# A change to a kernel

A Trainium2 kernel in raw Bass. Each change is traced through the code before it is run; then its result is given, and at the end why.

## The inputs

From the reference program:

~~~python
D_MODEL = 1024
BATCH = 1
SEQ = 256
DEPTH = 2
GRID_W = 64
CTX_LEN = 256
NA_HEAD_DIM = 64
NA_HEADS = (D_MODEL // 2) // NA_HEAD_DIM
NA_WIDTH = NA_HEADS * NA_HEAD_DIM
NA_KH = 8
NA_KW = 16
ML_HEAD_DIM = 128
ML_HEADS = (D_MODEL // 2) // ML_HEAD_DIM
ML_WIDTH = ML_HEADS * ML_HEAD_DIM
ML_CHUNK = 128
ML_GATE_CAP = 15.0
AB_IN_WIDTH = 3 * NA_WIDTH + 4 * ML_WIDTH + 4 * ML_HEADS
RW_HEAD_DIM = 64
RW_HEADS = D_MODEL // RW_HEAD_DIM
RW_DECAY_LORA = 64
RW_AAA_LORA = 64
RW_GATE_LORA = 160
RW_GN_EPS = 64e-5
D_FF = 4 * D_MODEL
ROPE_BASE = 10000.0
NORM_EPS = 1e-6
N_EVEN = (DEPTH + 1) // 2
N_ODD = DEPTH // 2
BLOCK = 128
D_FF_2 = 2816
EPS = 1e-6
SB_HEADS = 8
SB_HEAD_DIM = 64
SB_WIDTH = SB_HEADS * SB_HEAD_DIM
SG_GROUPS = 8
SG_GROUP_DIM = 64
SG_WIDTH = SG_GROUPS * SG_GROUP_DIM
SG_CHUNK = 128
EVEN_IN = 3 * SB_WIDTH + 2 * SG_WIDTH
EVEN_MIX = SB_WIDTH + SG_WIDTH
MLA_HEADS = 16
MLA_NOPE = 64
MLA_ROPE = 32
MLA_QK = MLA_NOPE + MLA_ROPE
MLA_V = 64
MLA_Q_LORA = 512
def setup_inputs(seed=0):
    out = dict(first_inputs(seed))
    for name, value in second_inputs(seed + 1).items():
        if name != "x":
            out[name + "_2"] = value
    return out
def setup_inputs(seed=0):
    import zlib
    import numpy as np
    out = dict(_drawn_inputs(seed))
    spreads = {}
    factors = {'na_q_norm': 8.0,
     'na_k_norm': 8.0,
     'na_rpb': 8.0,
     'ml_head_norm': 8.0,
     'rw_w1': 8.0,
     'rw_w2': 8.0,
     'rw_a0': 7.715,
     'rw_lnx_w': 6.427,
     'rw_lnx_b': 8.0,
     'ffn_pre_norm_2': 5.851,
     'mix_norm_2': 4.069,
     'sgu_ln_gain_2': 8.0,
     'sgu_ln_bias_2': 8.0,
     'mla_q_lora_gain_2': 8.0,
     'mla_kv_lora_gain_2': 8.0,
     'mla_q_gain_2': 8.0,
     'mla_k_gain_2': 8.0,
     'xmem_norm_2': 8.0,
     'xmem_mem_norm_2': 8.0,
     'xmem_q_gain_2': 8.0,
     'xmem_k_gain_2': 8.0,
     'ffn_post_norm_2': 7.003}
    for name, (base, spread) in spreads.items():
        noise = np.random.default_rng([zlib.crc32(name.encode()), seed]).standard_normal(out[name].shape)
        drawn = base * np.exp(spread * noise) if base else spread * noise
        out[name] = jnp.asarray(drawn.astype(out[name].dtype))
    for name, factor in factors.items():
        out[name] = (out[name] * factor).astype(out[name].dtype)
    return out
~~~

## The kernel

This version passes the check below. Parts that the changes do not touch are left out, as marked.

~~~python
# ... lines 1 to 4 stand in the diff
ALU = mybir.AluOpType
ACT = mybir.ActivationFunctionType
F32 = mybir.dt.float32
F32R = mybir.dt.float32r
I32 = mybir.dt.int32
AX = mybir.AxisListType
P = 128
T = 256
D = 1024
KT = D // P
RING = 3
# ... lines 16 to 23 left out
def constant_blocks():
    p = np.arange(P)[:, None]
    f = np.arange(P)[None, :]
    s64, t64 = np.arange(P)[:, None] % C, np.arange(C)[None, :]
    col, key = np.arange(P)[:, None] % GRID_W, np.arange(GRID_W)[None, :]
# ... lines 29 to 34 stand in the diff
        "window_add": np.where((key >= start) & (key < start + 16), 0.0, NEG),
        "st_fwd": p <= f,
# ... lines 37 to 40 left out
        "ones": np.ones((P, 64)),
    }
    one = np.ones((P, C))
# ... lines 44 to 62 left out
    at, out = 0, {}
# ... lines 64 to 67 left out
ROWS_A, ROWS_B = {}, {}
# ... lines 69 to 81 left out
    def wait_ge(self, sem, value):
        if self.passed.get(sem.name, 0) < value:
            self.eng.wait_ge(sem, value)
            self.passed[sem.name] = value
def bidir_dual_stack(nc, a, out, scratch_mod, scratch_rpb, noted):
    const_at, n_const = constant_columns()
    with ExitStack() as ctx:
        def sb(name, shape, dt=F32):
            return ctx.enter_context(nc.sbuf_tensor(name, shape, dt))
        sems, count, now, stages, own, tiles = {}, {}, {}, {}, {}, {}
        def sem(name):
            if name not in sems:
                sems[name] = ctx.enter_context(nc.semaphore(name))
            return sems[name]
        def stage(side, name):
            stages[side.name] = name
# ... lines 98 to 102 left out
        def up(side, event=None):
            name = f"{stages[side.name]}_by_{side.name}"
            own[side.name] = (add(name, 1, event), count[name])
            return own[side.name][0], 1
        def landing(event):
            return add("landed_" + str(event).replace(" ", "_"), 16, ("dma", event))
        def latest(side):
            return own[side.name]
        def when(event):
            if noted is None:
                return sem("uncounted"), 1
            name, value = noted[event]
            return sem(name), value
        def also(event, same):
            now[event] = now[same]
        def bank(b, tile):
            last, tiles[b] = tiles.get(b), tile
            return (sem("setup_by_pe"), 0) if last is None else when(("read", last))
        x = sb("x", [P, 2, D])
        cx = sb("cx", [P, 2, D])
# ... lines 123 to 125 left out
        colB = sb("colB", [P, P])
        modcol = sb("modcol", [P, 2, 96])
        adab = sb("adab", [P, 512])
        stat = sb("stat", [P, 256])
# ... lines 130 to 132 left out
        ARENA = 23588
        with ExitStack() as same_place:
            hT = same_place.enter_context(nc.sbuf_tensor("hT", [P, KT, 2 * T], F32))
            ring = same_place.enter_context(nc.sbuf_tensor("ring", [P, RING, SLAB], F32))
            arena = same_place.enter_context(nc.sbuf_tensor("arena", [P, ARENA], F32))
# ... lines 138 to 142 left out
        psum = ctx.enter_context(nc.psum_tensor("psum", [P, 8, 512], F32))
        def cst(name, n=P):
            at, w = const_at[name]
            return const[0:n, at:at + w]
        def area(at, *shape, rounded=False):
            n = int(np.prod(shape))
            v = (arena_parts if rounded else arena)[:, at:at + n]
            if len(shape) == 1:
                return v
            names = "abcde"[:len(shape)]
            return v.rearrange(f"p ({' '.join(names)}) -> p {' '.join(names)}",
                               **{k: s for k, s in zip(names[1:], shape[1:])})
        ident = cst("ident")
        slabs = []
        def plan(name, w, nk, n0, nn, k0=0, at=0):
# ... lines 158 to 202 left out
        for layer in range(2):
# ... lines 204 to 217 left out
        slab_at = {name: i for i, (name, _) in enumerate(slabs)}
        def slab(pe, name):
            i = slab_at[name]
            pe.wait_ge(*when(("slab", i)))
            return ring[:, i % RING, :].rearrange("p (k n) -> p k n", k=8)
# ... lines 223 to 240 left out
        for key, names, n in (("mlp0", mlp_slabs("mlp0"), 1), ("mlp0c", mlp_slabs("mlp0c"), 1),
                              ("mlp1", mlp_slabs("mlp1"), 1), ("pre0", ffn_slabs("pre0"), 1), ("sbg", sbg_slabs, 1),
                              ("mem0", mem_slabs(0), 1), ("post0", ffn_slabs("post0"), 1),
                              ("pre1", ffn_slabs("pre1"), 1), ("mem1", mem_slabs(1), 1),
                              ("post1", ffn_slabs("post1"), 1)):
# ... lines 246 to 301 left out
                            ins.then_inc(*up(pe, (name, "full", n, tiles[t])))
                    if k0 + nk == kt:
                        ins.then_inc(*up(pe, (name, "full", n, tiles[1])))
                        also(("used", slab_at[w]), (name, "full", n, tiles[1]))
# ... lines 306 to 315 left out
        def norm_act(act, key, src, needs=()):
# ... lines 317 to 358 left out
        PLUS = {"L0m": (0, 0, 3), "C0m": (0, 1, 3), "L1a": (1, 0, 0), "C1a": (1, 1, 0), "L1m": (1, 0, 3)}
# ... lines 360 to 396 left out
        def norm_tile_dve(dve, key, t):
            stage(dve, "norm")
            s = norm_stat(None, key)
            if key in PLUS and t == 0:
                layer, v, i = PLUS[key]
# ... lines 402 to 422 left out
        def norm_out_act(act, key):
            stage(act, "norm")
            scale, shift, dest = norm_form(key)
# ... lines 426 to 445 left out
        def norm_out_dve(dve, key):
            stage(dve, "norm")
            scale, shift, dest = norm_form(key)
# ... lines 449 to 541 left out
        def rows_pe(pe, name, lhs, tiles, kt, n_total, banks, needs=(), only=None, each=None):
# ... lines 543 to 546 left out
            for n in range(0, n_total, 512):
# ... lines 548 to 552 left out
                for k0 in range(0, kt, 8):
                    s = slab(pe, (name, n // 512, k0 // 8))
                    nk = min(8, kt - k0)
                    for t, tile in enumerate(tiles):
                        if k0 == 0:
                            pe.wait_ge(*bank(where[t], (name, n // 512, tile)))
                        for k in range(nk):
                            if each is not None:
                                pe.wait_ge(*when((each, k0 + k)))
# ... lines 562 to 564 left out
                            ins.then_inc(*up(pe, (name, "full", n // 512, tile)))
                    if k0 + nk == kt:
                        ins.then_inc(*up(pe, (name, "full", n // 512, tiles[-1])))
                        also(("used", slab_at[(name, n // 512, k0 // 8)]), (name, "full", n // 512, tiles[-1]))
                    else:
                        ins.then_inc(*up(pe, ("used", slab_at[(name, n // 512, k0 // 8)])))
# ... lines 571 to 578 stand in the diff
            nc.sync.dma_start(const[:, 0:n], a["const"][:, 0:n])\
                .then_inc(landing("const"), 16)
            nc.sync.dma_start(sc[0:ROWS_A["rows"], 0, 0:P], a["vec_a"])\
                .then_inc(landing("vec_a"), 16)
            nc.sync.dma_start(sc[0:ROWS_B["rows"], 1, 0:P], a["vec_b"])\
                .then_inc(landing("vec_b"), 16)
        def const_sp(sp):
            n = const_at["headones"][0]
# ... lines 587 to 603 stand in the diff
            pool.wait_ge(*latest(pool))
            nc.gpsimd.memset(epsc[:, 0:1], EPS).then_inc(*up(pool))
            pool.wait_ge(*latest(pool))
            pool.wait_ge(*when("pad zero"))
            nc.gpsimd.dma_start(pad.rearrange("p (a c) -> p a c", a=1)[:, :, 48:79], bass.AP(tensor=a["na_rpb"].tensor, offset=4 * 31,
                              ap=[[31, 7], [15 * 31, 8], [1, 31]]))\
                .then_inc(landing("rpb"), 16)
            nc.gpsimd.dma_start(gbc[:, 0:96], a["mla_q_gain_2"][0].partition_broadcast(P))\
                .then_inc(landing("q_gain"), 16)
# ... lines 613 to 617 left out
        def bias_pool(pool):
# ... lines 619 to 624 left out
            for r in range(4):
                qt, r2 = divmod(r, 2)
                nc.gpsimd.dma_start(nab[64 * r2:64 * r2 + 64, qt, :, :, :].rearrange("p a b c -> p (a b) c"), bass.AP(tensor=scratch_rpb.tensor, offset=(3 - r) * 8 * 64 * 127 + 63,
                                  ap=[[126, 64], [64 * 127, 32], [1, 64]]))\
                    .then_inc(landing("bias"), 16)
            pool.wait_ge(*when(("dma", "bias")))
            pool.wait_ge(*when(("dma", "const rest")))
            nc.gpsimd.tensor_tensor(
                nab.rearrange("p a b c d -> p (a b c) d"),
# ... lines 634 to 639 stand in the diff
                pe.wait_ge(*when(("dma", ev)))
                pe.wait_ge(*bank(i, ("vec", i)))
                n = rows["rows"]
                nc.tensor.transpose(psum[:, i, 0:n], sc[0:n, i, 0:P], ident[0:n, 0:n]).then_inc(*up(pe, ("vec", "turned", i)))
        def setup_dve(dve):
            for i, (col, rows) in enumerate(((colA, ROWS_A), (colB, ROWS_B))):
                dve.wait_ge(*when(("vec", "turned", i)))
                n = rows["rows"]
                nc.vector.tensor_copy(col[:, 0:n], psum[:, i, 0:n]).then_inc(*up(dve, ("read", ("vec", i))))
                dve.wait_ge(*latest(dve))
        def setup_act(act):
# ... lines 651 to 681 stand in the diff
            for _ in range(n):
                next(queue, None)
            stage(pe, held)
        def ada_rows_act(act, part):
# ... lines 686 to 703 stand in the diff
            dve.wait_ge(*when(("mod", "turned", part)))
            src = psum[:, b, 0:8 * ns].rearrange("p (j i v) -> p v i j", j=4, v=2)
            for v in range(2):
                at = 48 * v + 4 * n0
                ins = nc.vector.tensor_copy(modcol[:, layer, at:at + 4 * ns].rearrange("p (i j) -> p i j", j=4), src[:, v])
                ins.then_inc(*up(dve, ("read", ("mod", part)) if v else None))
            dve.wait_ge(*latest(dve))
# ... lines 711 to 717 stand in the diff
                    .then_inc(landing(f"mod {part}"), 16)
        def mcol(layer, vec, kind):
            at = 48 * vec + 8 * kind
            return modcol[:, layer, at:at + 8]
        def gate_load(pool, tag, dst, layer, vec, kind):
            nc.gpsimd.dma_start(dst, scratch_mod[layer, vec, kind * D:(kind + 1) * D].partition_broadcast(P))\
                .then_inc(landing(tag), 16)
# ... lines 725 to 770 left out
        def ab_in_pe(pe):
            stage(pe, "ab")
            for i, n in enumerate(AB_ORDER):
                for h in range(1 if n == 7 else 2):
                    pe.wait_ge(*when(("ab low", n, h)))
                    high, low = ab_high_at(n, h), ab_low(n, h)
# ... lines 777 to 804 left out
        def ab_out_act(act, i):
# ... lines 806 to 808 left out
            for t in range(4):
                act.wait_ge(*when(("ab_in", "full", n, 3 if name == "so" else t)))
                src = psum[:, t + 4 * ((i + 1) % 2), :]
                event = ("read", ("ab_in", n, t))
                if name == "so":
                    ins = nc.scalar.activation(so[:, t, :], src, ACT.Sigmoid)
                elif name == "kb":
                    ins = nc.scalar.activation(kb[:, t, :], src, ACT.Copy, scale=128 ** -0.5)
                elif name == "vb":
                    ins = nc.scalar.copy(vb[:, t, :, 0:128], src.rearrange("p (h d) -> p h d", h=4))
                else:
                    ins = nc.scalar.copy({"qa": qa, "ka": ka, "va": va, "qb": qb}[name][:, t, :], src)
                ins.then_inc(*up(act, event))
        def ab_in_act(act):
            for n in range(7):
                if n == 5:
# ... lines 825 to 830 stand in the diff
                if n < 6:
                    ab_high_act(act, n + 1, 1)
# ... lines 833 to 851 left out
                nc.vector.tensor_reduce(stat[:, 16 + 8 * i:24 + 8 * i], sq, AX.X, ALU.add).then_inc(*up(dve, ("qk", "squares", i)))
# ... lines 853 to 885 left out
                nc.gpsimd.tensor_tensor(r, r, half[:, 0:8], ALU.pow).then_inc(*up(pool, ("qk", "rstd", i)))
# ... lines 887 to 901 left out
        def att_pe(pe, key, units, needs=(), queue=None, each=0):
            stage(pe, "att")
            for event in needs:
                pe.wait_ge(*when(event))
            def scores(i):
                u = units[i]
                pe.wait_ge(*bank(i % 2, (key, "s", i)))
                n = len(u["qk"])
                for j, (l, r) in enumerate(u["qk"]):
                    ins = nc.tensor.matmul(psum[:, i % 2, 0:u["keys"]], l, r, start=(j == 0), stop=(j == n - 1))
                ins.then_inc(*up(pe, (key, "scores", i)))
            def turn(i):
                u = units[i]
                pe.wait_ge(*when((key, "probs", i)))
                pe.wait_ge(*bank(2 + i % 2, (key, "t", i)))
                for k in range(u["keys"] // P):
                    ins = nc.tensor.transpose(psum[:, 2 + i % 2, P * k:P * k + P], sc2[:, i % 2, P * k:P * k + P], ident)
                ins.then_inc(*up(pe, (key, "turned", i)))
            def values(i):
                u = units[i]
                pe.wait_ge(*when((key, "probsT", i)))
                pe.wait_ge(*bank(4 + i % 2, (key, "o", i)))
                nk = u["keys"] // P
                for j, (vs, part) in enumerate(u["v"]):
                    for k in range(nk):
                        v = vs(k)
                        w = v.shape[-1]
                        ins = nc.tensor.matmul(psum[part:part + w, 4 + i % 2, P * j:P * j + P], v,
                                               sc[:, 4 + i % 2, P * k:P * k + P], start=(k == 0), stop=(k == nk - 1))
                ins.then_inc(*up(pe, (key, "out", i)))
# ... lines 932 to 939 stand in the diff
                n, s, b = u["keys"], sc[:, i % 2, :], psum[:, i % 2, :]
                dve.wait_ge(*when((key, "scores", i)))
                if i == 0:
                    for event in after_first:
                        dve.wait_ge(*when(event))
                m = stat[:, 96 + 2 * (i % 4):97 + 2 * (i % 4)]
                nm = stat[:, 97 + 2 * (i % 4):98 + 2 * (i % 4)]
                if u["bias"] is None:
# ... lines 948 to 968 left out
            def normalise(i):
# ... lines 970 to 975 left out
                if i >= 2:
                    dve.wait_ge(*when((key, "turned", i - 2)))
                nc.vector.tensor_scalar(sc2[:, i % 2, 0:n], sc[:, 2 + i % 2, 0:n], ri, None, ALU.mult).then_inc(*up(dve, (key, "probs", i)))
                dve.wait_ge(*latest(dve))
            for step, i in unit_tick(len(units), maximum, normalise):
                step(i)
# ... lines 982 to 993 stand in the diff
            def exponent(i):
                u = units[i]
                n = u["keys"]
                act.wait_ge(*when((key, "max", i)))
                nm = stat[:, 97 + 2 * (i % 4):98 + 2 * (i % 4)]
                if i >= 2:
                    act.wait_ge(*when((key, "probs", i - 2)))
                src = psum[:, i % 2, 0:n] if u["bias"] is None else sc[:, i % 2, 0:n]
                nc.scalar.activation(sc[:, 2 + i % 2, 0:n], src, ACT.Exp, bias=nm,
                                            scale=scale if u["bias"] is None else 1.0,
# ... lines 1004 to 1013 stand in the diff
            n = units[i]["keys"]
            act.wait_ge(*when((key, "turned", i)))
            if i >= 2:
                act.wait_ge(*when((key, "out", i - 2)))
            nc.scalar.copy(sc[:, 4 + i % 2, 0:n], psum[:, 2 + i % 2, 0:n]).then_inc(*up(act, (key, "probsT", i)))
            also(("read", (key, "t", i)), (key, "probsT", i))
        out_high = area(8192, 8, 256, rounded=True)
        out_parts = (out_high, hT_parts)
        def out_high_act(act, name, k, n):
            held = stages[act.name]
# ... lines 1024 to 1029 left out
        def out_low_dve(dve, name, k, n=1):
            held = stages[dve.name]
# ... lines 1032 to 1047 left out
        def na_units():
            us = []
            for h in range(8):
                for qt in range(2):
                    r, f = head_rows(h), h // 2
                    us.append(dict(keys=512, qk=[(qaT[r, f, P * qt:P * qt + P], kaT[r, f, :])],
                                   bias=[(256, nab[:, qt, :, h, :]), (256, None)],
# ... lines 1055 to 1057 left out
        def ctx_units():
            us = []
            for h in range(8):
                for qt in range(2):
                    r, f = head_rows(h), h // 2
                    us.append(dict(keys=256, qk=[(qaT[r, f, 256 + P * qt:256 + P * qt + P], kaT[r, f, 256:512])],
                                   bias=None, v=[(lambda k, h=h: va[:, 2 + k, 64 * h:64 * h + 64], r.start)],
                                   dst=[hT[r, f, 256 + P * qt:256 + P * qt + P]]))
            return us
        na, cxa = na_units(), ctx_units()
# ... lines 1068 to 1090 left out
        def gates_act(act):
# ... lines 1092 to 1095 left out
            for g in range(4):
                rows = slice(32 * g, 32 * g + 4)
                nc.scalar.activation(capped[g], psum[rows, 4, :], ACT.Tanh, bias=stat[rows, 204:205],
                                            scale=1 / 15.0).then_inc(*up(act, ("read", "gates") if g == 3 else None))
# ... lines 1100 to 1119 left out
        def decay_dve(dve):
# ... lines 1121 to 1136 left out
            for j in range(4):
                for z in range(2):
                    t = ORDER[z][j]
                    s = slice(P * t, P * t + P)
                    last = P * t + (127 if z == 0 else 0)
# ... lines 1142 to 1182 left out
            nc.vector.tensor_copy(sc2[:, 2, 0:160], psum[:, 1, 0:160]).then_inc(*up(dve, ("read", "gate columns")))
# ... lines 1184 to 1209 left out
        def mlT_pe(pe):
            stage(pe, "mlT")
            pe.wait_ge(*when(("roped", 1)))
            for event in [("read", ("ab_in", n, t)) for n in (3, 4) for t in range(4)]:
                pe.wait_ge(*when(event))
            for i in range(8):
                pe.wait_ge(*bank(4 + i % 4, ("mlT", i)))
                for h in range(4):
                    ins = nc.tensor.transpose(psum[:, 4 + i % 4, P * h:P * h + P],
                                              (qb, kb)[i % 2][:, i // 2, P * h:P * h + P], ident)
                ins.then_inc(*up(pe, ("mlT", "full", i)))
# ... lines 1221 to 1226 stand in the diff
                                      psum[:, 4 + i % 4, :].rearrange("p (f t) -> p f t", f=4)).then_inc(*up(act, ("read", ("mlT", i))))
        def ml_pe(pe, queue):
            stage(pe, "ml")
            pe.wait_ge(*when(("read", ("mlT", 7))))
            pe.wait_ge(*when("v ones"))
            sel = cst("select4").rearrange("p (h m) -> p h m", h=4)
            for h in range(4):
                pe.wait_ge(*bank(1, ("ml", "S", h)))
                for t in range(4):
# ... lines 1236 to 1242 stand in the diff
                for j in range(4):
                    for z in range(2):
                        t = ORDER[z][j]
                        i = 4 * h + j
                        b = 4 + z + 2 * (j % 2)
                        s = slice(P * t, P * t + P)
                        pe.wait_ge(*bank(b, ("ml", "P", i, z)))
                        if j == 0:
                            pe.wait_ge(*when(("ml", "W", h, z)))
                            pe.wait_ge(*when(("ml", "K", h, z)))
                        nc.tensor.matmul(psum[:, b, 0:129], mlW[:, z, s], vb[:, t, h, :], start=True, stop=True)
# ... lines 1254 to 1260 stand in the diff
                for z in range(2):
# ... lines 1262 to 1267 stand in the diff
            for half_ in range(2):
                ab_out_high_act(act, 0, half_)
        def ml_pool(pool):
            stage(pool, "ml")
            pool.wait_ge(*when("v ones"))
            pool.wait_ge(*when(("read", "gate columns")))
            pool.wait_ge(*when(("roped", 1)))
            for h in range(4):
                for z in range(2):
                    if h:
                        pool.wait_ge(*when(("ml", "P full", 4 * h - 1, z)))
                    for t in range(4):
# ... lines 1280 to 1285 stand in the diff
            for h in range(4):
                for z in range(2):
                    dve.wait_ge(*when(("ml", "M full", h, z)))
                    for t in range(4):
                        nc.vector.tensor_scalar(mlD[:, z, P * t:P * t + P], psum[:, 2 + z, P * t:P * t + P],
                                                       mlc[:, 0, z, t, h:h + 1], 0.0, ALU.subtract, ALU.max).then_inc(*up(dve, ("ml", "D", h, z)))
                    also(("read", ("ml", "M", h, z)), ("ml", "D", h, z))
# ... lines 1293 to 1322 left out
                        nc.vector.tensor_tensor(y, psum[:, b, 0:129], y, ALU.add).then_inc(*up(dve, ("read", ("ml", "P", i, z))))
# ... lines 1324 to 1368 left out
        def merge_act(act):
            stage(act, "merge")
            for t in range(4):
                act.wait_ge(*when(("merge", "turned", t)))
                for h in range(4):
                    at = ROWS_A["head_norm"] + h
                    nc.scalar.activation(cat_high[1][:, h, P * t:P * t + P], psum[:, t, P * h:P * h + P], ACT.Copy,
                                         scale=colA[:, at:at + 1]).then_inc(*up(act, ("merge high", t)))
# ... lines 1377 to 1405 left out
            nc.vector.tensor_tensor(tmp, psum[:, b, :], gates[t // 2][:, 512 * n:512 * n + 512], ALU.mult).then_inc(*up(dve, ("read", (name, n, t))))
# ... lines 1407 to 1438 left out
        def ab_out_pe(pe, n, h):
            stage(pe, "ab_out")
            pe.wait_ge(*when(("ab_out low", n, h)))
            high, low = ab_out_high[n, h], ab_out_half(low_view, n, h)
# ... lines 1443 to 1505 left out
                        also(("used", slab_at[w]), (name + "_down", "full", n, tiles[1]))
# ... lines 1507 to 2133 left out
                            nc.tensor.matmul(t[r], g_block(f, z, c, "KT")[r, :], VS[r, c, f, :], start=True, stop=False)
# ... lines 2135 to 2284 left out
                nc.vector.tensor_tensor(o, o, psum[:, 4, 256:512], ALU.add).then_inc(*up(dve, ("read", ("y", f))))
# ... lines 2286 to 2331 left out
        def gain(name, layer=0, n=8):
            at = ROWS_B[name] + n * layer
            return colB[:, at:at + n]
        def add_rows_dve(dve, name, banks, scale, split=(), norm=None):
# ... lines 2336 to 2388 left out
        def swiglu_dve(dve, key, following=(), norm=None):
# ... lines 2390 to 2805 left out
        for h in range(16):
            for qt in range(2):
                r, f = head_rows(h), h // 2
                mla_units.append(dict(keys=P * (qt + 1),
                                      qk=[(mqT[0:96, h, P * qt:P * qt + P], mkT[0:96, h, 0:P * (qt + 1)])],
                                      bias=[(P, None)] * qt + [(P, cst("causal_add"))],
# ... lines 2812 to 2846 left out
            nc.vector.tensor_copy(xvm[l][:, i, n, :], psum[:, 6 + i, 256:512]).then_inc(*up(dve, ("read", (f"xkv{l}", n, i))))
# ... lines 2848 to 2883 left out
                    nc.vector.tensor_scalar(dst, src, colB[:, at:at + 1], None, ALU.mult).then_inc(*up(dve, ("read", (f"xT{l}", i))))
# ... lines 2885 to 2898 left out
        for l in range(2):
            x_units.append([])
            for h in range(4):
                for qt in range(2):
                    x_units[l].append(dict(keys=256, bias=None,
                                           qk=[(xqT[l][:, 2 * h + j, P * qt:P * qt + P], xkT[l][:, 2 * h + j, :])
# ... lines 2905 to 2911 left out
        def _(eng):
# ... lines 2913 to 2915 left out
            for i, (name, pieces) in enumerate(slabs):
# ... lines 2917 to 2926 left out
                view = ring[:, i % RING, :].rearrange("p (k n) -> p k n", k=8)
                for nk, at, nn, src in pieces:
                    nc.sync.dma_start(view[:, 0:nk, at:at + nn], src)\
                        .then_inc(add(f"slab_landed_{i % RING}", 16, ("slab", i)), 16)
            for n in range(2):
                for t in range(2):
                    sp.wait_ge(*when(("post1_down", "added", n, t)))
                    nc.sync.dma_start(out[0, P * t:P * t + P, 512 * n:512 * n + 512], x[:, t, 512 * n:512 * n + 512])\
                        .then_inc(landing("out"), 16)
            eng.wait_ge(sem("landed_out"), 64)
        @block.tensor
        def _(eng):
# ... lines 2939 to 2966 stand in the diff
            norm_turn_pe(pe, "L0m")
# ... lines 2968 to 3012 left out
        def _(eng):
            act = Side(eng, "act")
            stage(act, "setup")
            setup_act(act)
            norm_act(act, "L0a", x, [("dma", "x")])
            norm_act(act, "C0a", cx, [("dma", "ctx")])
# ... lines 3019 to 3021 left out
            ada_rows_act(act, 0)
# ... lines 3023 to 3039 stand in the diff
            act.wait_ge(*when(("ab_out half", 1)))
# ... lines 3041 to 3128 left out
        @block.vector
        def _(eng):
# ... lines 3131 to 3136 stand in the diff
                ab_low_dve(dve, 0, h)
            ada_turn_dve(dve, 0, 3)
            first_mod_dve(dve)
# ... lines 3140 to 3153 stand in the diff
                dve.wait_ge(*when(("dma", tag)))
# ... lines 3155 to 3225 left out
        def _(eng):
            pool = Side(eng, "pool")
            stage(pool, "setup")
            setup_pool(pool)
# ... lines 3230 to 3249 stand in the diff
                norm_rstd_pool(pool, "C0m", t)
            for t in range(2):
# ... lines 3252 to 3257 stand in the diff
            for f in range(9):
                slot_pool(pool, f)
                if f == 7:
                    pool.wait_ge(*when(("chains", 6)))
                    gate_load(pool, "gate r", gates_r[0], 1, 0, 2)
# ... lines 3263 to 3323 left out
~~~

## The check

Each version is built for the chip and then run in the instruction-level simulator with its race detector on. The run must end, and the outputs must be finite and agree with the reference within bounds. A version can fail by a data race, a semaphore race, a deadlock, NaN or inf, wrong values, a read of memory that it has not written, or a refusal by the build. The simulator fills memory that was never written with NaN and refuses most reads of bytes that still belong to an earlier tile.

## Change 1, to the kernel above

~~~diff
--- before.py
+++ after.py
@@ -1,4 +1,5 @@
 from contextlib import ExitStack
+from itertools import chain
 import numpy as np
 import concourse.bass as bass
 from concourse import mybir
@@ -29,6 +30,7 @@
     start = np.clip(col - 8, 0, GRID_W - 16)
     blocks = {
         "ident": p == f,
+        "pairsum": (p % 32 // 4 == np.arange(16)[None, :] // 2) & (p % 2 == np.arange(16)[None, :] % 2),
         "headones": (p // 64) == (f // 64),
         "causal_add": np.where(f <= p, 0.0, NEG),
         "strict": f < p,
@@ -571,8 +573,10 @@
         def rows_bank(name, n, i, tiles, banks):
             return banks[(n * len(tiles) + i) % len(banks)]
         HB = 12288
-        csil = area(23136, KT, 46)
-        pad = arena[0:56, 23000:23127]
+        csil = area(23108, KT, 60)
+        csil_parts = area(23108, KT, 60, rounded=True)
+        silu = stat[:, 96:112].rearrange("p (v k) -> p k v", v=2)
+        pad = arena[0:56, 9000:9127]
         nab = area(18448, 2, 4, 8, 64)
         def setup_sp(sp):
             n = const_at["headones"][0]
@@ -587,17 +591,16 @@
             nc.sync.dma_start(const[:, n:], a["const"][:, n:])\
                 .then_inc(landing("const rest"), 16)
         def setup_pool(pool):
+            nc.gpsimd.dma_start(x[:, :, :], a["x"][0].rearrange("(t p) d -> p t d", p=P))\
+                .then_inc(landing("x"), 16)
             nc.gpsimd.memset(csil, 0.0).then_inc(*up(pool, "csil zero"))
             pool.wait_ge(*latest(pool))
-            nc.gpsimd.dma_start(x[:, :, :], a["x"][0].rearrange("(t p) d -> p t d", p=P))\
-                .then_inc(landing("x"), 16)
             nc.gpsimd.dma_start(cx[:, :, :], a["ctx"][0].rearrange("(t p) d -> p t d", p=P))\
                 .then_inc(landing("ctx"), 16)
-            for part, (layer, n0, ns, base) in enumerate(ADA_PARTS):
-                for v in range(2):
-                    nc.gpsimd.dma_start(adab[base + v:base + 2 * ns:2, :],
-                                        a["ada_b"][layer, 512 * n0:512 * (n0 + ns)].rearrange("(i f) -> i f", f=512))\
-                        .then_inc(landing(f"ada_b {part}"), 16)
+            nc.gpsimd.memset(adab[:, :], 0.0).then_inc(*up(pool))
+            pool.wait_ge(*latest(pool))
+            for part in (0, 1, 3):
+                ada_bias_pool(pool, part)
             nc.gpsimd.memset(half[:, :], -0.5).then_inc(*up(pool))
             pool.wait_ge(*latest(pool))
             nc.gpsimd.memset(pad, 0.0).then_inc(*up(pool, "pad zero"))
@@ -634,6 +637,19 @@
                 nab.rearrange("p a b c d -> p (a b c) d"),
                 cst("window_add").unsqueeze(1).to_broadcast([P, 64, 64]), ALU.add).then_inc(*up(pool, "bias ready"))
             pool.wait_ge(*latest(pool))
+        def ada_bias_pool(pool, part):
+            layer, n0, ns, base = ADA_PARTS[part]
+            for v in range(2):
+                nc.gpsimd.dma_start(adab[base + v:base + 4 * ns:4, :],
+                                    a["ada_b"][layer, 512 * n0:512 * (n0 + ns)].rearrange("(i f) -> i f", f=512))\
+                    .then_inc(landing(f"ada_b {part}"), 16)
+        def late_bias_pool(pool):
+            stage(pool, "bias")
+            layer, n0, ns, base = ADA_PARTS[2]
+            pool.wait_ge(*when(("mod", "turned", 0)))
+            nc.gpsimd.memset(adab[base:base + 4 * ns, :], 0.0).then_inc(*up(pool))
+            pool.wait_ge(*latest(pool))
+            ada_bias_pool(pool, 2)
         def setup_pe(pe):
             pe.wait_ge(*when(("dma", "const")))
             for i, (rows, ev) in enumerate(((ROWS_A, "vec_a"), (ROWS_B, "vec_b"))):
@@ -651,31 +667,90 @@
             act.wait_ge(*when(("read", ("vec", 1))))
             act.wait_ge(*when("csil zero"))
             for i, name in enumerate(("c", "c_ctx")):
-                nc.scalar.activation(csil[:, :, 22 + i], colB[:, ROWS_B[name]:ROWS_B[name] + 8], ACT.Silu).then_inc(*up(act, "silu c"))
+                nc.scalar.activation(silu[:, :, i], colB[:, ROWS_B[name]:ROWS_B[name] + 8], ACT.Silu).then_inc(*up(act))
                 act.wait_ge(*latest(act))
-        ADA_PARTS = ((0, 0, 4, 64), (0, 4, 8, 32), (1, 0, 12, 0))
-        ADA_BANK = (2, 6, 0)
+            nc.scalar.copy(csil_parts[:, :, 28:30], silu).then_inc(*up(act, "silu high"))
+        def silu_low_dve(dve):
+            stage(dve, "setup")
+            dve.wait_ge(*when("silu high"))
+            nc.vector.tensor_tensor(csil_parts[:, :, 30:32], silu, csil[:, :, 28:30], ALU.subtract)\
+                .then_inc(*up(dve, "silu c"))
+        ADA_PARTS = ((0, 0, 4, 0), (0, 4, 8, 32), (1, 0, 4, 0), (1, 4, 8, 64))
+        ADA_BANK = (2, 6, 7, 0)
+        ADA_FIRST = (None, 0, 32, 48)
+        def ada_slab(g):
+            return ("ada0", 4 + g // 4, 0) if g < 32 else ("ada1", g // 4 - 8, 0)
+        def ada_quarter(view, g):
+            return view(ada_slab(g))[:, 2 * (g % 4):2 * (g % 4) + 2, :]
+        def ada_high_at(g):
+            return area(1024 * (g % 4) if g < 48 else (16400, 20496)[g % 2], 2, 512, rounded=True)
+        def ada_high_act(act, g):
+            held = stages[act.name]
+            stage(act, "ada_split")
+            act.wait_ge(*when(("slab", slab_at[ada_slab(g)])))
+            if g < 4:
+                act.wait_ge(*when(("qk", "turned", 7)))
+            elif g < 48:
+                act.wait_ge(*when(("ada quarter", g - 4)))
+            elif g < 50:
+                act.wait_ge(*when("gate columns full"))
+            else:
+                act.wait_ge(*when(("ada quarter", g - 2)))
+            nc.scalar.copy(ada_high_at(g), ada_quarter(raw_view, g)).then_inc(*up(act, ("ada high", g)))
+            stage(act, held)
+        def ada_low_dve(dve, g):
+            held = stages[dve.name]
+            stage(dve, "ada_split")
+            dve.wait_ge(*when(("ada high", g)))
+            nc.vector.tensor_tensor(ada_quarter(low_view, g), ada_quarter(raw_view, g),
+                                    ada_high_at(g).bitcast(F32), ALU.subtract).then_inc(*up(dve, ("ada low", g)))
+            stage(dve, held)
+        def ada_low_pool(pool, g):
+            held = stages[pool.name]
+            stage(pool, "ada_split")
+            pool.wait_ge(*when(("ada high", g)))
+            nc.gpsimd.tensor_tensor(ada_quarter(low_view, g), ada_quarter(raw_view, g),
+                                    ada_high_at(g).bitcast(F32), ALU.subtract).then_inc(*up(pool, ("ada low", g)))
+            stage(pool, held)
+        def ada_ahead(u):
+            return range(min(48, 3 * u // 2 + 4), min(48, 3 * (u + 1) // 2 + 4))
+        def ada_each(u):
+            return 3 * (u + 1) // 2 - 3 * u // 2
         def ada_matmuls(pe, part):
             layer, n0, ns, base = ADA_PARTS[part]
-            rows = psum[0:2 * ns, ADA_BANK[part], :]
+            rows = psum[0:4 * ns, ADA_BANK[part], :]
             stage(pe, "ada")
             pe.wait_ge(*bank(ADA_BANK[part], ("ada", part)))
             pe.wait_ge(*when("silu c"))
             pe.wait_ge(*when(("dma", f"ada_b {part}")))
             pe.wait_ge(*when(("dma", "const")))
-            at = slice(base, base + 2 * ns)
+            at = slice(base, base + 4 * ns)
             nc.tensor.matmul(rows, ident[at, at], adab[at, :], start=True, stop=False)
             for i in range(ns):
                 name = (f"ada{layer}", n0 + i, 0)
-                for k in range(KT):
+                live = slice(28 - 4 * i, 28 - 4 * i + 4 * ns)
+                for q in range(4):
                     stage(pe, "ada")
-                    s = slab(pe, name)
-                    ins = nc.tensor.matmul(rows, csil[:, k, 22 - 2 * i:22 - 2 * i + 2 * ns], s[:, k, :],
-                                           start=False, stop=(i == ns - 1 and k == KT - 1))
-                    if k == KT - 1:
-                        event = ("ada", "full", part) if i == ns - 1 else None
-                        ins.then_inc(*up(pe, event))
-                        now[("used", slab_at[name])] = (f"ada_by_{pe.name}", count[f"ada_by_{pe.name}"])
+                    last = i == ns - 1 and q == 3
+                    if part == 0:
+                        s = slab(pe, name)
+                        for k in (2 * q, 2 * q + 1):
+                            ins = nc.tensor.matmul(rows, csil[:, k, live], s[:, k, :], start=False, stop=last and k == 7)
+                    else:
+                        g = ADA_FIRST[part] + 4 * i + q
+                        pe.wait_ge(*when(("ada low", g)))
+                        high, low = ada_high_at(g), ada_quarter(low_view, g)
+                        for j in range(2):
+                            for w in (high, low):
+                                ins = nc.tensor.matmul(rows, csil_parts[:, 2 * q + j, live], w[:, j, :], start=False,
+                                                       stop=last and j == 1 and w is low)
+                    if part or q == 3:
+                        ins.then_inc(*up(pe, ("ada", "full", part) if last else None))
+                        here = (f"ada_by_{pe.name}", count[f"ada_by_{pe.name}"])
+                        if part:
+                            now[("ada quarter", g)] = here
+                        if q == 3:
+                            now[("used", slab_at[name])] = here
                     yield
         def fill(pe, queue, n):
             held = stages[pe.name]
@@ -686,18 +761,32 @@
             stage(act, "ada")
             layer, n0, ns, base = ADA_PARTS[part]
             act.wait_ge(*when(("ada", "full", part)))
-            nc.scalar.copy(adab[base:base + 2 * ns, :], psum[0:2 * ns, ADA_BANK[part], :])\
+            nc.scalar.copy(adab[base:base + 4 * ns, :], psum[0:4 * ns, ADA_BANK[part], :])\
                 .then_inc(*up(act, ("read", ("ada", part))))
             also(("ada", "rows", part), ("read", ("ada", part)))
         def ada_turn_pe(pe, part, b):
             stage(pe, "ada")
             layer, n0, ns, base = ADA_PARTS[part]
-            at = slice(base, base + 2 * ns)
+            at = slice(base, base + 4 * ns)
             pe.wait_ge(*when(("ada", "rows", part)))
             pe.wait_ge(*bank(b, ("mod", part)))
             for j in range(4):
-                ins = nc.tensor.transpose(psum[:, b, 2 * ns * j:2 * ns * j + 2 * ns], adab[at, P * j:P * j + P], ident[at, at])
+                ins = nc.tensor.matmul(psum[:, b, 2 * ns * j:2 * ns * j + 2 * ns], adab[at, P * j:P * j + P],
+                                       cst("pairsum")[at, 0:2 * ns], start=True, stop=True)
             ins.then_inc(*up(pe, ("mod", "turned", part)))
+        def ada_sum_pe(pe, part, b):
+            stage(pe, "ada")
+            layer, n0, ns, base = ADA_PARTS[part]
+            at = slice(base, base + 4 * ns)
+            pe.wait_ge(*bank(b, ("sum", part)))
+            nc.tensor.matmul(psum[0:2 * ns, b, :], cst("pairsum")[at, 0:2 * ns], adab[at, :], start=True, stop=True)\
+                .then_inc(*up(pe, ("sum", "full", part)))
+        def ada_sum_act(act, part, b):
+            stage(act, "ada")
+            layer, n0, ns, base = ADA_PARTS[part]
+            act.wait_ge(*when(("sum", "full", part)))
+            nc.scalar.copy(adab[base:base + 2 * ns, :], psum[0:2 * ns, b, :]).then_inc(*up(act, ("read", ("sum", part))))
+            also(("ada", "sums", part), ("read", ("sum", part)))
         def ada_turn_dve(dve, part, b):
             stage(dve, "ada")
             layer, n0, ns, base = ADA_PARTS[part]
@@ -711,7 +800,7 @@
         def ada_store_pool(pool, part):
             stage(pool, "ada")
             layer, n0, ns, base = ADA_PARTS[part]
-            pool.wait_ge(*when(("ada", "rows", part)))
+            pool.wait_ge(*when(("ada", "sums", part)))
             for v in range(2):
                 nc.gpsimd.dma_start(scratch_mod[layer][v, 512 * n0:512 * (n0 + ns)].rearrange("(i f) -> i f", f=512),
                                     adab[base + v:base + 2 * ns:2, :])\
@@ -825,6 +914,8 @@
                     ab_high_act(act, 7, 0)
                 if n < 6:
                     ab_high_act(act, n + 1, 0)
+                if n == 4:
+                    act.wait_ge(*when(("dma", "rpb rows")))
                 if n == 6:
                     gates_act(act)
                 ab_out_act(act, AB_ORDER.index(n))
@@ -932,8 +1023,8 @@
             for step, i in unit_tick(len(units), scores, None, turn, values):
                 step(i)
                 if queue is not None and step is values:
-                    fill(pe, queue, each)
-        def att_dve(dve, key, units, scale, probs=True, after_first=(), mem_after={}, rows=None):
+                    fill(pe, queue, each if isinstance(each, int) else each(i))
+        def att_dve(dve, key, units, scale, probs=True, after_first=(), mem_after={}, rows=None, split=None):
             stage(dve, "att")
             def maximum(i):
                 u = units[i]
@@ -982,12 +1073,15 @@
                 if step is normalise and i in mem_after:
                     mem_out_dve(dve, 1, mem_after[i])
                     stage(dve, "att")
+                if step is normalise and split is not None:
+                    for g in split(i):
+                        ada_low_dve(dve, g)
                 if step is normalise and rows is not None and i in (5, 7):
                     out_low_dve(dve, rows, i - 5, 2)
             if rows is not None:
                 for k in (4, 6):
                     out_low_dve(dve, rows, k, 2)
-        def att_act(act, key, units, scale, needs=(), rows=None):
+        def att_act(act, key, units, scale, needs=(), rows=None, split=None):
             stage(act, "att")
             for event in needs:
                 act.wait_ge(*when(event))
@@ -1004,10 +1098,15 @@
                                             accum_out=stat[:, 104 + i % 4:105 + i % 4]).then_inc(*up(act, (key, "exp", i)))
                 if u["bias"] is None:
                     also(("read", (key, "s", i)), (key, "exp", i))
+                if split == 0 and i < 4:
+                    ada_high_act(act, i)
             def out(i):
                 att_out(act, key, units, i)
                 if rows is not None and i % 2:
                     out_high_act(act, rows, i - 1, 2)
+                if split is not None:
+                    for g in ada_ahead(split + i):
+                        ada_high_act(act, g)
             for step, i in unit_tick(len(units), exponent, None, lambda i: att_probsT(act, key, units, i), out):
                 step(i)
         def att_probsT(act, key, units, i):
@@ -1221,6 +1320,7 @@
         def mlT_act(act):
             stage(act, "mlT")
             act.wait_ge(*when(("qk", "turned", 7)))
+            act.wait_ge(*when(("ada", "full", 2)))
             for i in range(8):
                 act.wait_ge(*when(("mlT", "full", i)))
                 nc.scalar.copy((qbT, kbT)[i % 2][:, :, P * (i // 2):P * (i // 2) + P],
@@ -1236,7 +1336,6 @@
                     ins = nc.tensor.matmul(psum[:, 1, P * t:P * t + P], kbT[:, h, P * t:P * t + P],
                                            qbT[:, h, P * t:P * t + P], start=True, stop=True)
                 ins.then_inc(*up(pe, ("ml", "S full", h)))
-                fill(pe, queue, 2)
                 for z in range(2):
                     pe.wait_ge(*bank(2 + z, ("ml", "M", h, z)))
                     nc.tensor.matmul(psum[:, 2 + z, :], sel[0:4, h, :], gm[0:4, z, :], start=True, stop=True).then_inc(*up(pe, ("ml", "M full", h, z)))
@@ -1254,7 +1353,7 @@
                         nc.tensor.matmul(psum[:, b, 258:387], mlK[:, z, s], vb[:, t, h, :], start=True, stop=True)
                         pe.wait_ge(*when(("ml", "state", i, z)))
                         nc.tensor.matmul(psum[:, b, 129:258], qbT[:, h, s], mlC[:, z, :], start=True, stop=True).then_inc(*up(pe, ("ml", "P full", i, z)))
-                        fill(pe, queue, 2)
+                        fill(pe, queue, 1)
         def ml_act(act):
             stage(act, "ml")
             for h in range(4):
@@ -1262,6 +1361,8 @@
                     act.wait_ge(*when(("ml", "D", h, z)))
                     nc.scalar.activation(mlD[:, z, :], mlD[:, z, :], ACT.Exp, scale=-1.0).then_inc(*up(act, ("ml", "E", h, z)))
                     act.wait_ge(*latest(act))
+                for g in range(48 + 8 * h, 56 + 8 * h):
+                    ada_high_act(act, g)
                 if h == 0:
                     cat_high_act(act)
                     stage(act, "ml")
@@ -1280,6 +1381,8 @@
                         nc.gpsimd.tensor_scalar(mlK[:, z, P * t:P * t + P], kb[:, t, P * h:P * h + P],
                                                         mlc[:, 1, z, t, h:h + 1], None, ALU.mult).then_inc(*up(pool, ("ml", "K", h, z)))
                         pool.wait_ge(*latest(pool))
+                for g in range(48 + 8 * h, 56 + 8 * h):
+                    ada_low_pool(pool, g)
         def ml_dve(dve):
             stage(dve, "ml")
             mask = (cst("st_fwd"), cst("st_bwd"))
@@ -2939,28 +3042,31 @@
             pe = Side(eng, "pe")
             stage(pe, "setup")
             setup_pe(pe)
-            ada = [ada_matmuls(pe, part) for part in range(3)]
-            fill(pe, ada[0], 16)
+            ada = [ada_matmuls(pe, part) for part in range(4)]
+            fill(pe, ada[0], 8)
             first_turn_pe(pe, "L0a")
-            fill(pe, ada[0], 8)
+            fill(pe, ada[0], 4)
             first_turn_pe(pe, "C0a")
-            fill(pe, ada[0], 8)
+            fill(pe, ada[0], 4)
             fill(pe, ada[0], 1)
             ada_turn_pe(pe, 0, 3)
             ab_in_pe(pe)
             qk_norm_pe(pe)
-            att_pe(pe, "na", na, [("read", ("qkT", i)) for i in range(8)], ada[1], 2)
-            att_pe(pe, "cx", cxa, (), ada[1], 2)
-            fill(pe, ada[1], 1)
-            fill(pe, ada[2], 24)
+            ada_next = chain(ada[1], ada[2])
+            att_pe(pe, "na", na, [("read", ("qkT", i)) for i in range(8)], ada_next, ada_each)
+            att_pe(pe, "cx", cxa, (), ada_next, ada_each)
+            fill(pe, ada_next, 1)
+            ada_turn_pe(pe, 1, 2)
+            ada_turn_pe(pe, 2, 3)
+            ada_sum_pe(pe, 1, 0)
             decay_pe(pe)
             mlT_pe(pe)
-            ml_pe(pe, ada[2])
-            fill(pe, ada[2], 1)
+            ml_pe(pe, ada[3])
+            fill(pe, ada[3], 1)
             ab_out_pe(pe, 0, 0)
             merge_pe(pe)
-            ada_turn_pe(pe, 1, 2)
-            ada_turn_pe(pe, 2, 3)
+            ada_turn_pe(pe, 3, 2)
+            ada_sum_pe(pe, 3, 3)
             ab_out_pe(pe, 0, 1)
             ab_out_pe(pe, 1, 0)
             ab_out_pe(pe, 1, 1)
@@ -3023,17 +3129,20 @@
             first_high_act(act)
             ab_in_act(act)
             qk_turn_act(act)
-            att_act(act, "na", na, 0.125, [("ab_in", "full", 6, 3)])
-            att_act(act, "cx", cxa, 0.125)
-            ada_rows_act(act, 1)
+            att_act(act, "na", na, 0.125, [("ab_in", "full", 6, 3)], split=0)
+            att_act(act, "cx", cxa, 0.125, split=16)
             softplus_act(act)
+            for part in (1, 2):
+                ada_rows_act(act, part)
+            ada_sum_act(act, 1, 0)
             decay_act(act)
             mlT_act(act)
             ml_act(act)
-            ada_rows_act(act, 2)
+            ada_rows_act(act, 3)
             ab_out_high_act(act, 1, 0)
             merge_act(act)
             ab_out_high_act(act, 1, 1)
+            ada_sum_act(act, 3, 3)
             for key in ("L0m", "C0m"):
                 for t in range(2):
                     squares_act(act, key, "ab_out", 0, t)
@@ -3131,6 +3240,7 @@
             dve = Side(eng, "dve")
             stage(dve, "setup")
             setup_dve(dve)
+            silu_low_dve(dve)
             first_rows_dve(dve)
             first_out_dve(dve)
             for h in range(2):
@@ -3140,14 +3250,18 @@
             gates_dve(dve)
             ab_in_dve(dve)
             qk_turn_dve(dve)
-            att_dve(dve, "na", na, 0.125, after_first=["bias ready"])
-            att_dve(dve, "cx", cxa, 0.125)
+            att_dve(dve, "na", na, 0.125, after_first=["bias ready"],
+                    split=lambda i: ([i] if i < 4 else []) + (list(ada_ahead(i - 3)) if i >= 3 else []))
+            for g in ada_ahead(13):
+                ada_low_dve(dve, g)
+            att_dve(dve, "cx", cxa, 0.125, split=lambda i: ada_ahead(14 + i))
             decay_dve(dve)
             decay_out_dve(dve)
+            for part, b in ((1, 2), (2, 3)):
+                ada_turn_dve(dve, part, b)
             ml_dve(dve)
             merge_dve(dve)
-            ada_turn_dve(dve, 1, 2)
-            ada_turn_dve(dve, 2, 3)
+            ada_turn_dve(dve, 3, 2)
             for half_ in range(2):
                 ab_out_low_dve(dve, 1, half_)
             for tag in ("gate a0", "gate a1"):
@@ -3230,20 +3344,20 @@
             norm_pool(pool, "L0a")
             norm_pool(pool, "C0a")
             bias_pool(pool)
+            late_bias_pool(pool)
             qk_norm_pool(pool)
             rope_pool(pool)
             ada_store_pool(pool, 1)
             ml_pool(pool)
-            ada_store_pool(pool, 2)
             merge_pool(pool)
             pool.wait_ge(*when(("dma", "mod 1")))
-            pool.wait_ge(*when(("dma", "mod 2")))
             pool.wait_ge(*when(("merge", "turned", 3)))
             gate_load(pool, "gate a0", gates_a[0], 0, 0, 2)
             gate_load(pool, "gate a1", gates_a[1], 0, 1, 2)
             pool.wait_ge(*when(("merge", "turned", 3)))
             gate_load(pool, "gate m0", gates_m[0], 0, 0, 5)
             gate_load(pool, "gate m1", gates_m[1], 0, 1, 5)
+            ada_store_pool(pool, 3)
             for t in range(2):
                 norm_rstd_pool(pool, "L0m", t)
             for t in range(2):
@@ -3252,6 +3366,7 @@
                 norm_rstd_pool(pool, "L1a", t)
             for t in range(2):
                 norm_rstd_pool(pool, "C1a", t)
+            pool.wait_ge(*when(("dma", "mod 3")))
             rw_pool(pool)
             for tick in range(EARLY, TICKS):
                 near_pool(pool, 0, tick)
~~~

### Trace

1. Hunks in order.
 - Import `chain`; new constant `pairsum` [128,16], placed between `ident` and `headones`.
 - `csil` becomes `area(23108, KT, 60)` with a float32r view; `silu` lives in `stat[:, 96:112]`; `pad` moves to columns 9000:9127.
 - Pool setup: x DMA first, `adab` memset, biases for parts 0, 1, 3; `late_bias_pool` handles part 2.
 - silu is split high/low by ACT and DVE. There are four `ADA_PARTS`, banks 2, 6, 7, 0, and quarter-slab splits `ada_high`/`ada_low`.
 - `ada_turn_pe` becomes a pairsum matmul; `ada_sum_*` is new; the store waits on sums.
 - ACT waits on `rpb rows` at n==4; `mlT_act` waits on `ada full 2`; fills and splits are threaded through attention and ml; main sequences are reordered.

2. Sizes. csil: 8*60 = 480, and 23108+480 = 23588 = `ARENA`, so it ends exactly at the bound. nab: 18448+4096 = 22544, below it. Old `pad` (23000:23127) would have overlapped the new csil, which explains the move. Growth of const is 64 bytes per partition; the total cannot be formed.

3. Row arithmetic. `live = slice(28-4*i, 28-4*i+4*ns)`: the high columns 28+v fall on row 4i+v, the low columns 30+v on 4i+2+v. For ns=8: i=0 gives 28..60, i=7 gives 0..32, both inside 60. Bias rows `base+v:base+4*ns:4` match 4i+v, and the low rows hold memset zeros. `pairsum` maps rows 4i+v and 4i+2+v to column 2i+v. `ada_turn_dve` reads "(j i v)", which is 2ns*j+2i+v: agrees.

4. Is `pairsum` loaded in time? The first const DMA covers columns 0 to `const_at["headones"][0]`, and `pairsum` precedes headones in the dict. PE has waited on `("dma","const")`. Operand bases are 0, 32, 0, 64, equal on both matmul operands; the Trainium skill's tensor engine page wants such starts at 0/32/64/96.

5. silu. ACT writes `silu[:, :, i]`, waits `latest`, copies to 28:30 and raises `silu high`. DVE waits on that, writes 30:32 and raises `silu c`. The csil memset precedes ACT through `csil zero`, hence DVE too. Later writers of stat 96..107 in attention follow DVE's own read. Norm's use of stat is left out.

6. adab. Full memset, `pool.wait_ge(*latest(pool))`, then DMAs. Part 2 reuses rows 0:16: `pool.wait_ge(*when(("mod", "turned", 0)))` follows PE's read of part 0, and that read followed the ACT write. Part 2 is never stored to DRAM: is any of it loaded? Its columns 0..2047 are kinds 0 and 1; printed layer-1 gate load uses kind 2, starting at 2048, in part 3. Pool waits `mod 3` before `rw_pool`.

7. pad at 9000. Which tile sits there? `kb` is n 4 (mlT waits on reads of n 3 and 4); its address is left out, but the added `act.wait_ge(*when(("dma", "rpb rows")))` at n==4 fits a tile at 8192. Other early users of those columns are not printed.

8. Fill counts. Part 0 yields 4*4 = 16; fills 8+4+4, plus 1 to end it. Parts 1 and 2 yield 32+16 = 48. `ada_each` alternates 1, 2, so 24 per sixteen units, 48 over na and cx; the extra fill ends the chain. Part 3 yields 32, and ml fills 4*4*2 = 32. Complete.

9. Splits cover which g? ACT: exponents 0..3 give 0..3; out(u) gives `ada_ahead(u)`: u=0 → 4, u=1 → 5, 6, u=15 → 26, 27, u=29 → 47, u=31 → empty. DVE: na i=15 gives `ada_ahead(12)` = 22; then `ada_ahead(13)` = 23, 24; cx i=0 → 25, i=15 → `ada_ahead(29)` = 47. Every g 0..47 is split exactly once on each side.

10. Could this deadlock? High g waits quarter g-4; out(u) asks for quarters 3u//2 onward, which PE fills after values(u), whose result out(u) also needs. PE after values(5) needs low 7 and 8; low 8 is in `ada_ahead(3)`, after DVE normalise(6); high 8 comes from ACT out(3). Nothing there asks for values(5) or later. First trip: values(0) needs g 0, from exponent 0 and normalise 0. Across na's end: values(15) needs 22, 23; 23 follows all na normalises and high 23 comes from out(13). `unit_tick` is left out, but its stage lags would have to exceed the natural ones to form a cycle.

11. Hazards on the high slots. Slots 0..4095: first use waits `("qk","turned",7)`; reuse waits quarter g-4, incremented by PE's last reading matmul. `mlT_act` then writes qbT/kbT after the new wait on `("ada","full",2)`. Slab reuse: `used` is set at q==3, after PE's reads, which follow DVE's low and ACT's high reads. In-place low write reads its own element.

12. ml. g runs 48..79, slabs ada1 4..11. High waits quarter g-2, slots 16400 and 20496; the latter overlaps nab, whose readers end in na before `gate columns full`. What else lies at 16400 is not printed. Order at h: ACT E(h), then highs; Pool K(h), then lows; PE fills one per P full. Low g needs high g needs quarter g-2: progress holds, and K(h+1) waits only on PE work of h.

13. Banks. Part 1 on 6 and part 2 on 7 are outside attention's 0..5. Turn 1 on bank 2, turn 2 on 3, sum 1 on 0, each with `bank(...)`. Does `decay_pe` use 2 or 3? That would wait on `ada_turn_dve`, placed after `decay_out_dve`, a cycle. The printed decay result is bank 1 only; the rest is left out. Part 3 on bank 0 waits sum 1's read, and ml uses 1..7. Accumulation in banks 6, 7, 0 has one start each.

14. Sum 3 on bank 3 follows merge. ACT reads it after `ab_out_high_act(1, 1)`. `ab_out_pe(0,0)` is issued before merge, so n=0 plausibly holds banks 4..7, and only n=1 would need bank 3. No printed line makes high (1,1) wait on n=1.

15. Store: `ada_sum_act` overwrites adab[base:base+2ns] after the sum matmul; the turn's read precedes it on PE, where, per the tensor engine page, matmuls complete in program order. `landed` counts for `mod 1` and `mod 3` are separate semaphores.

16. Weighing. No printed line gives a certain fault. The riskiest new access is the high quarter in 0..4095 against qbT/kbT, closed by `act.wait_ge(*when(("ada", "full", 2)))`. Residual doubt sits in unprinted arena tenants near 9000, 16400 and 23504, and in `decay_pe`'s banks. Forecast: it should pass.

Verdict before the run: it passes the check (chance of passing: 73 in 100).

### Result

The version read memory that it had not written, or went out of bounds.

~~~text
RuntimeError: Attempt to read data for sbuf tensor arena (id: 20) accessed memory that's potentially conflicting with
  - arena_parts (line 92, 
~~~

## Trying a fix

The message, cut after "(line 92, ", says that a read through `arena` met bytes belonging to `arena_parts`. The two tensors share memory. ACT writes `csil_parts[:, :, 28:30]`; the added `silu_low_dve` then reads `csil[:, :, 28:30]` through `arena`, likely the first refused read. DVE adds columns 30:32 through `arena_parts`, and part 0's matmuls read `csil[:, k, live]`, which holds all four. The reverse slip stands beside it: `memset(csil, 0.0)` writes through `arena`, while parts 1 to 3 read those zeros through `csil_parts`. No semaphore is missing. A repair can give the whole block to `arena_parts` before its first use and read it there, bitcast to F32 where F32 is wanted, as the split already does with `ada_high_at(g).bitcast(F32)`. Mending one read would leave the others.

~~~diff
--- before.py
+++ after.py
@@ -576,4 +576,5 @@
         csil = area(23108, KT, 60)
         csil_parts = area(23108, KT, 60, rounded=True)
+        csil_plain = csil_parts.bitcast(F32)
         silu = stat[:, 96:112].rearrange("p (v k) -> p k v", v=2)
         pad = arena[0:56, 9000:9127]
@@ -667,4 +668,6 @@
             act.wait_ge(*when(("read", ("vec", 1))))
             act.wait_ge(*when("csil zero"))
+            nc.scalar.copy(csil_parts, csil).then_inc(*up(act))
+            act.wait_ge(*latest(act))
             for i, name in enumerate(("c", "c_ctx")):
                 nc.scalar.activation(silu[:, :, i], colB[:, ROWS_B[name]:ROWS_B[name] + 8], ACT.Silu).then_inc(*up(act))
@@ -674,5 +677,5 @@
             stage(dve, "setup")
             dve.wait_ge(*when("silu high"))
-            nc.vector.tensor_tensor(csil_parts[:, :, 30:32], silu, csil[:, :, 28:30], ALU.subtract)\
+            nc.vector.tensor_tensor(csil_parts[:, :, 30:32], silu, csil_plain[:, :, 28:30], ALU.subtract)\
                 .then_inc(*up(dve, "silu c"))
         ADA_PARTS = ((0, 0, 4, 0), (0, 4, 8, 32), (1, 0, 4, 0), (1, 4, 8, 64))
@@ -736,5 +739,5 @@
                         s = slab(pe, name)
                         for k in (2 * q, 2 * q + 1):
-                            ins = nc.tensor.matmul(rows, csil[:, k, live], s[:, k, :], start=False, stop=last and k == 7)
+                            ins = nc.tensor.matmul(rows, csil_plain[:, k, live], s[:, k, :], start=False, stop=last and k == 7)
                     else:
                         g = ADA_FIRST[part] + 4 * i + q
~~~

ACT copies all 480 zeroed columns into `csil_parts` after `csil zero`, and waits before it writes the silu. Every later read of the block then goes through `arena_parts`, and `silu c` still follows all its writers. No space is added, and ACT's count rises by one, tracked by `latest`. The copy in place has the form of the existing split. Open risks are the left-out tenants near 9000 and 16400, `decay_pe`'s banks, and numeric bounds; the fix is more likely than not to pass. Chance of passing: 66 in 100.

The patched version passed the check.

The run confirms that the four edits together pass the check; the patched version was not run on a chip. It does not show which read was refused first, nor that `csil_parts` reads of the memset's zeros would have been refused, since no hunk ran alone. The bytes and values used stay the same, so the patch quiets the check. That `arena_parts` lies over `arena` rests on the message and on `area`, since the lines that make `arena_parts` are left out. The patch costs ACT one copy and one more wait before the silu, and gives up no part of the change.

## Why change 1 failed

The rule that decides comes from the message: the simulator refuses most reads through one tensor of bytes that belong to another tensor over the same place, whatever waits stand between. Before the change, the printed accesses to `csil` all went through one view of `arena`, so the rule had nothing to refuse.

In both views the same columns name the same bytes, written and ordered by `silu high`, so only the checker objects.

The trace in hindsight. Step 5 went wrong. It closed on semaphores alone: "DVE waits on that, writes 30:32 and raises `silu c`". It left out that this subtract also reads `csil[:, :, 28:30]`. Step 1 had noted "a float32r view" without asking which tensor it belongs to.

The printed code answered that: `(arena_parts if rounded else arena)` in `area` picks a different tensor, and the change's own `ada_high_at(g).bitcast(F32)` reads split data back through the tensor that wrote it. `csil` did not follow this pattern; the patched version does.

Step 16 called the high quarters in 0..4095 the riskiest new access; the failure lay elsewhere. Its forecast carried the omission of step 5 forward: it weighed waits and unprinted tenants, and not the mixed reads of `csil`. The recounts of steps 8 and 9 hold: 16, 48 and 32 yields, with g 0 to 47 split once on each side.

To carry over. When a change reaches the same bytes through two tensors laid over one place, as a float32 and a float32r tensor here, check for each read which tensor its bytes were last written through; a semaphore between writer and reader does not satisfy this checker, while a `bitcast` of the writing view does.
